# A change to a kernel

A Trainium2 kernel in Tile. Each change is traced through the code before it is run; then its result is given, and at the end why.

## The inputs

From the reference program:

~~~python
D_MODEL = 2048
BATCH = 1
SEQ = 256
DEPTH = 1
HEAD_DIM = 128
N_ATT_HEADS = D_MODEL // (2 * HEAD_DIM)
N_RET_HEADS = D_MODEL // (2 * HEAD_DIM)
D_ATT = N_ATT_HEADS * HEAD_DIM
D_RET = N_RET_HEADS * HEAD_DIM
D_MIX = D_ATT + D_RET
D_IN_PROJ = 3 * D_ATT + 4 * D_RET
DILATED_PATTERNS = ((128, 1), (512, 4), (2048, 16))
RET_CHUNK = 128
D_FF = -(-(8 * D_MODEL) // (3 * 256)) * 256
EPS = 1e-6
kernel_name = 'hybrid_dilated_attn_retention_block'
_drawn_inputs = setup_inputs
def setup_inputs(seed: int = 0) -> dict:
    key = jax.random.key(seed)
    ks = jax.random.split(key, 16)
    f32 = jnp.float32
    nrm = lambda k, shape, scale: jax.random.normal(k, shape, f32) * scale
    gain = lambda k, shape: 1.0 + 0.01 * jax.random.normal(k, shape, f32)
    base = np.log(-np.log(1.0 - 2.0 ** (-5.0 - np.arange(N_RET_HEADS)))).astype(np.float32)
    base = jnp.asarray(base)[None, :]
    return {
        'x': jax.random.normal(ks[0], (BATCH, SEQ, D_MODEL), f32),
        'norm_mix_w': gain(ks[1], (DEPTH, D_MODEL)),
        'w_in': nrm(ks[2], (DEPTH, D_MODEL, D_IN_PROJ), D_MODEL ** -0.5),
        'ret_decay_fwd': base + 0.05 * jax.random.normal(ks[3], (DEPTH, N_RET_HEADS), f32),
        'ret_decay_bwd': base + 0.05 * jax.random.normal(ks[4], (DEPTH, N_RET_HEADS), f32),
        'ret_norm_w': gain(ks[5], (DEPTH, D_RET)),
        'w_out': nrm(ks[6], (DEPTH, D_MIX, D_MODEL), D_MIX ** -0.5),
        'norm_ffn_w': gain(ks[7], (DEPTH, D_MODEL)),
        'w_gate': nrm(ks[8], (DEPTH, D_MODEL, D_FF), D_MODEL ** -0.5),
        'w_up': nrm(ks[9], (DEPTH, D_MODEL, D_FF), D_MODEL ** -0.5),
        'w_down': nrm(ks[10], (DEPTH, D_FF, D_MODEL), D_FF ** -0.5),
        'norm_final_w': gain(ks[11], (D_MODEL,)),
    }
def setup_inputs(seed=0):
    import zlib
    import numpy as np
    out = dict(_drawn_inputs(seed))
    spreads = {}
    factors = {'norm_mix_w': 5.845, 'ret_norm_w': 8.0, 'norm_ffn_w': 8.0, 'norm_final_w': 5.812}
    for name, (base, spread) in spreads.items():
        noise = np.random.default_rng([zlib.crc32(name.encode()), seed]).standard_normal(out[name].shape)
        drawn = base * np.exp(spread * noise) if base else spread * noise
        out[name] = __import__('jax').numpy.asarray(drawn.astype(out[name].dtype))
    for name, factor in factors.items():
        out[name] = (out[name] * factor).astype(out[name].dtype)
    return out
~~~

## The kernel

This version passes the check below.

~~~python
import math
from contextlib import ExitStack
import concourse.bass as bass
import concourse.tile as tile
from concourse import mybir
from concourse._compat import with_exitstack
from concourse.masks import make_identity
F32 = mybir.dt.float32
F32R = mybir.dt.float32r
AF = mybir.ActivationFunctionType
ALU = mybir.AluOpType
AX = mybir.AxisListType
P = 128
D = 2048
S = 256
DH = 128
NH = 8
FF = 5632
EPS = 1e-6
KT = D // P
NB = 512
SCALE = DH ** -0.5
NEG = -1e30
GROUPS = ((0, 4, 4), (4, 8, 4), (8, 11, 2))
INPUT = (((0, 0), (1, 0)), ((2, 0), (2, 1)), ((0, 1), (1, 1)), ((3, 0), (4, 0)), ((5, 0), (6, 0)), ((3, 1), (4, 1)), ((5, 1), (6, 1)))
KIND_IN = ("in0", "in1", "in", "in_c", "in_c", "in_c", "in_c")
AHEAD = 3
MAIN = "1a 5a H 2a C T 3a C 6a C 7a 1b C 4a 5b C 2b 6b C 7b M C C 3b 4b"
ORDERS = {
    "in0": "C C C C N C C C C C C C C C C C C",
    "in1": "1a 5a C 2a C 3a C H C T C T C 6a C 7a M C C 4a C C C",
    "in": "1a 5a H C 2a C T 3a C T C 6a C 7a M C C C 4a C C C C",
    "in_c": "C H C T C T C C C C C C C C C C C C C",
    "out0": "1a 5a H C 2a T C 6a 7a M C 3a C 4a C C C C C C C C",
    "out1": "1a 5a 2a C 3a C T 6a C 7a C M C 4a C T C C C C C C",
    "gu_first": "1a 5a 2a C T C C T C 3a 6a C 7a C 4a M C C C C C C",
    "main": MAIN,
    "short": "1a 5a H 2a C T 3a C 6a C 7a C M C 4a C C C",
    "final": "1a 5a 2a C 3a C 6a C 7a M C 4a K K K K Z",
}
def steps_of(kind):
    out, k = [], 4 * sum(w[0] == "1" for w in ORDERS[kind].split())
    for w in ORDERS[kind].split():
        if w in "CK":
            out.append((w, k))
            k += 1
        elif w[0].isdigit():
            out.append((int(w[0]), "ab".index(w[1])))
        else:
            out.append((w, 0))
    return out
def tiles_of(kind):
    out = []
    for what, n in steps_of(kind):
        if what in ("C", "K"):
            out.append(n)
        else:
            out += [(n, r, c) for r, c in {1: [(0, 0), (0, 1), (1, 1)], 2: [(1, 0)]}.get(what, [])]
    return out
def kinds_gu():
    out = []
    for lo, hi, _ in GROUPS:
        out.append(["gu_first" if fb == 0 else "main" for fb in range(lo, hi)])
    return out
def kinds_dn():
    return [["short", "final"] if s == 2 else ["main", "main"] for _, _, s in GROUPS]
@with_exitstack
def encoder_layer(ctx: ExitStack, tc: tile.TileContext, xT, x, gains, gain_f, decay, tab, bias, w_st, y):
    nc = tc.nc
    const = ctx.enter_context(tc.tile_pool(name="const", bufs=1))
    rawp = ctx.enter_context(tc.tile_pool(name="rawp", bufs=1))
    wsp = ctx.enter_context(tc.tile_pool(name="wsp", bufs=5))
    actp = ctx.enter_context(tc.tile_pool(name="actp", bufs=24))
    resp = ctx.enter_context(tc.tile_pool(name="resp", bufs=4))
    tmp = ctx.enter_context(tc.tile_pool(name="tmp", bufs=8))
    psm = ctx.enter_context(tc.tile_pool(name="banks", bufs=8, space=bass.MemoryType.PSUM))
    flat = "p f t -> p (f t)"
    homes = {"c": 3, "22": 3, "12": 2, "t": 1}
    def atile(name, home=None, dtype=F32R):
        if home:
            return rawp.tile([P, 2, 2, S], dtype, tag=f"raw{home}", name=name, bufs=homes[home])
        return actp.tile([P, 2, 2, S], dtype, tag="act", name=name)
    def ttile(name):
        return tmp.tile([P, 2, S], F32, tag="tmp", name=name)
    def ps1(name):
        return psm.tile([P, 2 * S], F32, tag="psm", name=name)
    def halves(ps):
        return ps.rearrange("p (i t) -> p i t", i=2)
    zero = actp.tile([P, NB], F32R, tag="act", name="zero")
    nc.gpsimd.memset(zero.bitcast(F32), 0.0)
    nw = const.tile([P, 2 * KT + NH], F32, name="nw")
    nc.scalar.dma_start(nw, gains)
    ident = const.tile([P, P], F32, name="ident")
    make_identity(nc, ident)
    mean_h = const.tile([P, 1], F32, name="mean_h")
    nc.gpsimd.memset(mean_h, 1.0 / DH)
    mhalf = const.tile([P, 4], F32, name="mhalf")
    nc.gpsimd.memset(mhalf, -0.5)
    rates = const.tile([P, 2 * NH], F32, name="rates")
    r1 = const.tile([P, 2], F32, name="r1")
    r2 = const.tile([P, 2], F32, name="r2")
    facs = const.tile([P, 2], F32, name="facs")
    sums_x, sums_h, sums_y = (const.tile([P, 2, 4], F32, name=f"sums_{n}") for n in "xhy")
    queue, later, soon, slots, stream = {}, [], [], ([], []), []
    def ch(ins):
        ins = ins.ins
        if ins.engine in queue:
            tc.add_manual_dep(
                ins, queue[ins.engine].name,
                mybir.DependencyInfo(mybir.DependencyClass.NoSync, mybir.DependencyReason.DATA), reason="stream",
            )
        queue[ins.engine] = ins
    def copy(out, src, func=AF.Copy, **kw):
        ch(nc.scalar.activation(out, src, func, **kw))
    def tt(out, x, y, op):
        ch(nc.vector.tensor_tensor(out, x, y, op=op))
    def stt(out, x, s, y, op0, op1):
        ch(nc.vector.scalar_tensor_tensor(out, x, s, y, op0=op0, op1=op1))
    def halved(to, src):
        copy(to[:, :, 0, :], src)
        tt(to[:, :, 1, :], src, to[:, :, 0, :].bitcast(F32), ALU.subtract)
    def weighed(to, src, w):
        for f in range(2):
            copy(to[:, f, 0, :], src[:, f, :], scale=w[:, f:f + 1])
            stt(to[:, f, 1, :], src[:, f, :], w[:, f:f + 1], to[:, f, 0, :].bitcast(F32), ALU.mult, ALU.subtract)
    def plus(out, other):
        if len(out.shape) == 3:
            out, other = (t.rearrange("p n c -> p (n c)") for t in (out, other))
        ch(nc.gpsimd.dma_start(out, other, accum_op=ALU.add))
    def pair_sums(t, name):
        s = ttile(f"s_{name}")
        a11, a21, a12, a22 = (t[:, f, i * P:(i + 1) * P] for f in range(2) for i in range(2))
        s5, s2, s3, s4 = (s[:, f, i * P:(i + 1) * P] for f in range(2) for i in range(2))
        a = atile(f"sa_{name}")
        def add():
            for out, p, q, op in ((s5, a22, a21, ALU.subtract), (s2, a11, s5, ALU.add),
                                  (s3, a11, a21, ALU.subtract), (s4, a12, s2, ALU.subtract)):
                tt(out, p, q, op)
        later.extend([add, lambda: halved(a, s)])
        return a
    def square(out, src, func=AF.Square, **kw):
        copy(out, src, func, **kw)
    def factor(f, sums):
        ch(nc.vector.tensor_reduce(f, sums, axis=AX.X, op=ALU.add))
        ch(nc.vector.tensor_scalar(f, f, 1.0 / D, EPS, op0=ALU.mult, op1=ALU.add))
        ch(nc.gpsimd.tensor_tensor(f, f, mhalf[:, :f.shape[1]], op=ALU.pow))
    tiles = iter([w_st[i] for i in range(w_st.shape[0])])
    class Block:
        def __init__(self, name, kind, a, sa, end, hooks=(), parts=None, need=None):
            self.name, self.a, self.sa, self.end, self.hooks = name, a, sa, end, {k: list(v) for k, v in dict(hooks).items()}
            self.parts, self.need, self.fine = parts, need, need is not None
            self.banks, self.raws, self.begun, self.left, self.kept, self.share = {}, {}, set(), {}, [], {}
            self.steps = steps_of(kind)
            for what, n in self.steps:
                for r in {"C": (2, 3, 4, 8), "K": (2, 3), "Z": ()}.get(what, (what,) if isinstance(what, int) else ()):
                    self.left[r] = self.left.get(r, 0) + (3 if what in ("C", "K") else 6)
                if what == "K":
                    for r in (4, 8):
                        self.left[r] += 3
            stream.extend((self, what, n) for what, n in self.steps)
        def bank(self, r):
            if r not in self.banks:
                self.banks[r] = ps1(f"p{r}_{self.name}")
            return self.banks[r]
        def products(self, *rxw):
            for pairs in (((0, 0), (1, 0)), ((0, 1),)):
                for r, x, w in rxw:
                    for u, v in pairs:
                        self.left[r] -= 1
                        ch(nc.tensor.matmul(self.bank(r), x[u], w[v], start=r not in self.begun, stop=self.left[r] == 0))
                        self.begun.add(r)
        def done(self, *rs):
            for r in rs:
                if self.left[r] == 0:
                    i, n = {2: (0, 0), 3: (0, 1), 4: (1, 0), 8: (1, 1)}[r]
                    self.end(self, i, n, self.banks[r])
                    self.left[r] = -1
        def quarter(self, src, q):
            f, i = divmod(q, 2)
            return [src[:, f, u, i * P:(i + 1) * P] for u in range(2)]
        def raw(self, home):
            return rawp.tile([P, 2, NB], F32, tag=f"raw{home}", name=f"raw{home}_{self.name}", bufs=homes[home])
        def load(self, home):
            raw = self.raw(home)
            nc.sync.dma_start(raw, next(tiles).rearrange("p (n c) -> p n c", c=NB))
            return raw
        def halve(self, raw):
            ws = wsp.tile([P, 2, 2, NB], F32R, tag="ws", name=f"ws_{self.name}")
            halved(ws, raw)
            return ws
        def prepare(self, what, m):
            if self.need:
                for p in ([m // 2] if what == "C" else [2 * m, 2 * m + 1]):
                    self.need(p)
            if what == "C" and self.fine:
                self.fine = False
                raw, src = self.raw("c"), next(tiles)
                ws = wsp.tile([P, 2, 2, NB], F32R, tag="ws", name=f"ws_{self.name}")
                for n in range(2):
                    nc.sync.dma_start(raw[:, n], src[:, n * NB:(n + 1) * NB])
                    copy(ws[:, n, 0], raw[:, n])
                    tt(ws[:, n, 1], raw[:, n], ws[:, n, 0].bitcast(F32), ALU.subtract)
                return ws
            if what == "C":
                return self.halve(self.load("c"))
            if what == "K":
                raw = self.load("c")
                out = []
                for n in range(2):
                    ws = actp.tile([P, 2, NB], F32R, tag="act", name=f"wl_{m}_{n}")
                    copy(ws[:, 0], raw[:, n])
                    tt(ws[:, 1], raw[:, n], ws[:, 0].bitcast(F32), ALU.subtract)
                    out.append(ws)
                return out
            if what == 1:
                r11, r12, r22 = (self.load(h) for h in ("c", "12", "22"))
                ws = self.halve(r11)
                t1 = self.raw("t")
                tt(t1, r11, r12, ALU.add)
                plus(r12, r22)
                for r, t in ((5, t1), (6, t1), (7, r12), (3, r22)):
                    self.raws[m, r] = t
                return ws
            if what == 2:
                self.raws[m, 2] = self.raws[m, 4] = self.load("22")
            ws = self.halve(self.raws[m, what])
            if what == 5:
                tt(self.raws[m, 5], self.raws[m, 5], self.raws[m, 3], ALU.add)
            elif what == 2:
                plus(self.raws[m, 2], self.raws[m, 6])
            return ws
        def classical(self, ws, k, i, n):
            return (2, 3, 4, 8)[2 * i + n], self.quarter(self.a[k // 2], 2 * (k % 2) + i), ws[n]
        def run(self, what, m, ws):
            if what == "M":
                self.mid()
            elif what == "C":
                ws = [[ws[:, q, v] for v in range(2)] for q in range(2)]
                each = [self.classical(ws, m, i, n) for i in range(2) for n in range(2)]
                if self.left[2] == 3:
                    for one in each:
                        self.products(one)
                else:
                    self.products(*each)
                self.done(2, 3, 4, 8)
            elif what == "K":
                self.kept.append((m, [[w[:, v] for v in range(2)] for w in ws]))
                self.products(*(self.classical(self.kept[-1][1], m, 0, n) for n in range(2)))
                self.done(2, 3)
            elif what == "Z":
                for n in range(2):
                    for k, w in self.kept:
                        self.products(self.classical(w, k, 1, n))
                    self.done((4, 8)[n])
            elif isinstance(what, int):
                src, q = {1: (self.a, 0), 2: (self.a, 2), 3: (self.sa, 3), 4: (self.a, 3),
                          5: (self.sa, 0), 6: (self.sa, 1), 7: (self.sa, 2)}[what]
                self.products(*((what, self.quarter(src[2 * m + u], q), [ws[:, u, v] for v in range(2)]) for u in range(2)))
                if what in (2, 3, 4):
                    self.done(what)
            elif self.hooks.get(what):
                self.hooks[what].pop(0)()
        def mid(self):
            b = self.banks
            p1, u, w, z = (ttile(f"part{n}_{self.name}").rearrange(flat) for n in range(4))
            self.share = {(0, 0): p1, (1, 0): u, (0, 1): w, (1, 1): z}
            v = ttile(f"v_{self.name}").rearrange(flat)
            copy(p1, b[1])
            tt(v, p1, b[6], ALU.subtract)
            stt(w, b[5], -1.0, v, ALU.mult, ALU.subtract)
            tt(u, b[7], v, ALU.add)
            tt(z, w, b[7], ALU.subtract)
            if self.parts == "mid":
                self.add_parts()
        def add_parts(self):
            for (i, n), t in self.share.items():
                plus(ht[self.q + n][:, i], t)
    def turned(t, p, name):
        pt = halves(ps1(f"pt_{name}{p}"))
        for f in range(2):
            for i in range(2):
                ch(nc.tensor.transpose(pt[:, f, i * P:(i + 1) * P], t(i)[:, (2 * p + f) * P:(2 * p + f + 1) * P], ident))
        return pt
    def turn(t, name, dst, w=None, sums=None, home=None):
        for p in range(2):
            pt = turned(t, p, name)
            a = atile(f"{name}_{p}", home)
            c = len(dst)
            dst.append(a)
            if sums is None:
                soon.append(lambda a=a, pt=pt, c=c: halved(a, pt) if w is None else weighed(a, pt, w[:, 2 * c:2 * c + 2]))
                continue
            o = ttile(f"o_{name}{p}")
            def take(a=a, pt=pt, c=c, o=o):
                if w is None:
                    copy(o, pt)
                else:
                    for f in range(2):
                        copy(o[:, f], pt[:, f], scale=w[:, 2 * c + f:2 * c + f + 1])
                halved(a, o)
            soon.append(take)
            sums.append(pair_sums(o, f"{name}_{p}"))
    def end_take(block, i, n, bank):
        block.share[i, n] = ttile(f"part{i}{n}_{block.name}").rearrange(flat)
        copy(block.share[i, n], bank)
    def end_scaled(block, i, n, bank):
        r = r1[:, i:i + 1]
        if block.values and n == 0:
            v = atile(f"v_{i}_{block.name}").rearrange("p a b t -> p (a b t)").rearrange("p (u c) -> p u c", u=2)
            copy(v[:, 0], bank, scale=r)
            stt(v[:, 1], bank, r, v[:, 0].bitcast(F32), ALU.mult, ALU.subtract)
            v_r[i, block.half] = v
        else:
            block.share[i, n] = ttile(f"part{i}{n}_{block.name}").rearrange(flat)
            copy(block.share[i, n], bank, scale=r)
    def end_share(block, i, n, bank):
        tt(block.share[i, n], bank, block.share[i, n], ALU.add)
    n1, n1_sums = [None] * (KT // 2), [None] * 2
    def need(p):
        if n1[p] is not None:
            return
        t = ttile(f"x_{p}")
        w = nw[:, 2 * p:2 * p + 2]
        n1[p] = atile(f"n1_{p}")
        if p < 2:
            nc.sync.dma_start(t, xT[p])
            for f in range(2):
                copy(t[:, f], t[:, f], scale=w[:, f:f + 1])
            halved(n1[p], t)
            n1_sums[p] = pair_sums(t, f"n1_{p}")
        else:
            for f in range(2):
                nc.sync.dma_start(t[:, f], xT[p][:, f])
            weighed(n1[p], t, w)
    def measure_x():
        got = []
        def fetch(q, i):
            got.append((q, i, ttile(f"xs{q}{i}").rearrange(flat)))
            ch(nc.gpsimd.dma_start(got[-1][2], x[q][:, i]))
        def take():
            q, i, o = got.pop(0)
            square(o, o, accum_out=sums_x[:, i, q:q + 1])
        for n in range(10):
            later.append(lambda n=n: (n < 8 and fetch(*divmod(n, 2)), n > 1 and take()))
            later.append(lambda: None)
    q_a, k_a, q_r, k_r, v_a, v_r, g_r = [], [], [], [], {}, {}, []
    mixed, mixed_sums = [None] * (KT // 2), []
    tables = []
    def load_tables():
        tables.append(resp.tile([P, 2, 2, S], F32, tag="res", name="tabs"))
        nc.sync.dma_start(tables[0], tab)
        nc.sync.dma_start(rates, decay.partition_broadcast(P))
        copy(rates, rates, AF.Exp)
    def scaled(block, *ns):
        for n in ns:
            for i in range(2):
                copy(block.share[i, n], block.share[i, n], scale=r1[:, i:i + 1])
    def values(block, n, dst, first):
        for i in range(2):
            v = actp.tile([P, 2, NB], F32R, tag="act", name=f"v{first}_{i}_{block.name}")
            t, r = block.share[i, n], r1[:, i:i + 1]
            copy(v[:, 0], t, scale=r)
            stt(v[:, 1], t, r, v[:, 0].bitcast(F32), ALU.mult, ALU.subtract)
            dst[i, first] = v
    def scores(q, k, f, name):
        ps = halves(ps1(f"ps_{name}"))
        for i in range(2):
            qh, ql = (q[:, f, u, i * P:(i + 1) * P] for u in range(2))
            for n, (a, b) in enumerate(((qh, k[:, f, 0, :]), (qh, k[:, f, 1, :]), (ql, k[:, f, 0, :]))):
                ch(nc.tensor.matmul(ps[:, i, :], a, b, start=n == 0, stop=n == 2))
        return ps
    def mix_values(v, j, pp, name):
        ps = halves(ps1(f"ps_{name}"))
        for f, p in enumerate(pp):
            c = (2 * j + f) % 4 * P
            for i in range(2):
                vh, vl = (v[i, j // 2][:, u, c:c + P] for u in range(2))
                for n, (a, b) in enumerate(((vh, p[:, i, 0, :]), (vh, p[:, i, 1, :]), (vl, p[:, i, 0, :]))):
                    ch(nc.tensor.matmul(ps[:, f, :], a, b, start=i + n == 0, stop=i == 1 and n == 2))
        return ps
    def attention(j):
        s, st, pp, ps, o = {}, {}, [None] * 2, {}, []
        def fetch(f):
            if f == 0:
                s[2] = resp.tile([P, 2, 2, S], F32, tag="res", name=f"s{j}")
            s[f] = s[2][:, f]
            ch(nc.gpsimd.dma_start(s[f], bias[2 * j + f]))
        def score(f):
            ps[f] = scores(q_a[j], k_a[j], f, f"sa{2 * j + f}")
        def top(f):
            stt(s[f], ps[f], SCALE, s[f], ALU.mult, ALU.add)
            st[f] = tmp.tile([P, 6], F32, tag="st", name=f"st{2 * j + f}", bufs=4)
            ch(nc.vector.tensor_reduce(st[f][:, 0:2], s[f], axis=AX.X, op=ALU.max, negate=True))
        def expo(f):
            for i in range(2):
                copy(s[f][:, i, :], s[f][:, i, :], AF.Exp, bias=st[f][:, i:i + 1], accum_out=st[f][:, 2 + i:3 + i])
        def norm(f):
            ch(nc.vector.reciprocal(st[f][:, 4:6], st[f][:, 2:4]))
            for i in range(2):
                ch(nc.vector.tensor_scalar(s[f][:, i, :], s[f][:, i, :], st[f][:, 4 + i:5 + i], None, op0=ALU.mult))
        def turn_p(f):
            ps[f] = halves(ps1(f"pt{2 * j + f}"))
            for i in range(2):
                for u in range(2):
                    ch(nc.tensor.transpose(ps[f][:, i, u * P:(u + 1) * P], s[f][:, u, i * P:(i + 1) * P], ident))
        def parts(f):
            pp[f] = atile(f"p{2 * j + f}")
            halved(pp[f], ps[f])
        def mix():
            ps[2] = mix_values(v_a, j, pp, f"oa{j}")
        def take():
            o.append(ttile(f"om{j}"))
            copy(o[0], ps[2])
            mixed[j] = atile(f"ma{j}")
            halved(mixed[j], o[0])
            if j < 2:
                mixed_sums.append(pair_sums(o[0], f"ma{j}"))
        return [([(fetch, 0), (fetch, 1)], []), ([], []), ([], [(score, 0)]), ([(top, 0)], [(score, 1)]), ([(expo, 0), (top, 1)], []),
                ([(norm, 0), (expo, 1)], []), ([(norm, 1)], [(turn_p, 0)]), ([(parts, 0)], [(turn_p, 1)]),
                ([(parts, 1)], []), ([], [(mix,)]), ([(take,)], [])]
    kept = {}
    def retention_scores(j):
        d, ps = [None] * 3, [None] * 2
        kept[j] = [None] * 2
        def decays(f):
            h = 2 * j + f
            if f == 0:
                d[2] = atile(f"d{j}", "22" if j % 2 else "t", F32)
            d[f] = d[2][:, f]
            copy(d[f], tables[0][:, 0], scale=rates[:, h:h + 1])
            stt(d[f], tables[0][:, 1], rates[:, NH + h:NH + h + 1], d[f], ALU.mult, ALU.add)
        def expo(f):
            copy(d[f], d[f], AF.Exp)
        def score(f):
            ps[f] = scores(k_r[j], q_r[j], f, f"sr{2 * j + f}")
        def weigh(f):
            stt(d[f], ps[f], SCALE, d[f], ALU.mult, ALU.mult)
        def parts(f):
            kept[j][f] = atile(f"r{2 * j + f}")
            halved(kept[j][f], d[f])
        return [([(decays, 0)], []), ([(expo, 0), (decays, 1)], [(score, 0)]), ([(weigh, 0), (expo, 1)], [(score, 1)]),
                ([(parts, 0), (weigh, 1)], []), ([(parts, 1)], [])]
    def retention_mix(j):
        t = {}
        def mix():
            t["ps"] = mix_values(v_r, j, kept[j], f"or{j}")
        def take():
            t["o"], sq = ttile(f"ort{j}"), ttile(f"orq{j}")
            copy(t["o"], t["ps"])
            square(sq, t["ps"])
            t["sq"] = sq.rearrange(flat)
        def measure():
            t["pm"] = ps1(f"pm_r{j}")
            for n in range(4):
                ch(nc.tensor.matmul(t["pm"][:, n:n + 1], t["sq"][:, n * P:(n + 1) * P], mean_h, start=True, stop=True))
        def root():
            t["c"] = tmp.tile([P, 4], F32, tag="ms", name=f"ms_r{j}", bufs=2)
            ch(nc.vector.tensor_scalar(t["c"], t["pm"][:, :4], EPS, None, op0=ALU.add))
            ch(nc.gpsimd.tensor_tensor(t["c"], t["c"], mhalf, op=ALU.pow))
        def spread():
            t["pr"] = ps1(f"pr_r{j}")
            for n in range(4):
                ch(nc.tensor.transpose(t["pr"][:, n * P:(n + 1) * P], t["c"][:, n:n + 1].to_broadcast([P, P]), ident))
        def weigh():
            o = t["o"]
            tt(o, o, halves(t["pr"]), ALU.mult)
            for f in range(2):
                w = nw[:, 2 * KT + 2 * j + f:2 * KT + 2 * j + f + 1]
                stt(o[:, f], o[:, f], w, g_r[j][:, f], ALU.mult, ALU.mult)
        def close():
            mixed[NH // 2 + j] = atile(f"mr{j}")
            halved(mixed[NH // 2 + j], t["o"])
        return [([], [(mix,)]), ([(take,)], []), ([], [(measure,)]), ([(root,)], []), ([], [(spread,)]), ([(weigh,)], []), ([(close,)], [])]
    def side_by_side(line, apart, *chains):
        for n in range(max(apart * k + len(c) for k, c in enumerate(chains))):
            here = [c[n - apart * k] for k, c in enumerate(chains) if 0 <= n - apart * k < len(c)]
            slots[line].append(tuple([step for c in here for step in c[e]] for e in range(2)))
    def slot(line, open_banks):
        if not line:
            return
        own, pe = line[0]
        while own:
            step, *args = own.pop(0)
            step(*args)
        if pe and not open_banks:
            return
        for step, *args in pe:
            step(*args)
        line.pop(0)
    def gates(block, half):
        g = resp.tile([P, 2, 2, S], F32, tag="res", name=f"g{half}")
        for p in range(2):
            pt = turned(lambda i: block.share[i, 1], p, f"g{half}")
            soon.append(lambda p=p, pt=pt: copy(g[:, p], pt, AF.Silu))
            g_r.append(g[:, p])
    def many(*steps):
        def run():
            for step, *args in steps:
                step(*args)
        return run
    prev = None
    for b, sections in enumerate(INPUT + ((None, None),)):
        hooks = {}
        if b == 0:
            hooks = {"N": [measure_x]}
        else:
            (sec, half), _ = INPUT[b - 1]
            if sec in (0, 3):
                q, k = (q_a, k_a) if sec == 0 else (q_r, k_r)
                more = {1: [], 3: [(side_by_side, 0, 5, attention(2), attention(3))],
                        4: [(load_tables,), (side_by_side, 1, 3, retention_scores(0), retention_scores(1))],
                        6: [(side_by_side, 1, 3, retention_scores(2), retention_scores(3))]}[b]
                hooks = {"H": [many(*([(factor, r1, sums_x)] if b == 1 else []), *([(scaled, prev, 0, 1)] if sec == 0 else []))],
                         "T": [many((turn, lambda i, c=prev: c.share[i, 0], f"q{b}", q, None, None, "12" if sec else None)),
                               many((turn, lambda i, c=prev: c.share[i, 1], f"k{b}", k, None, None, "22" if sec else None), *more)]}
            elif sec == 2:
                hooks = {"H": [many((later.append, lambda c=prev: values(c, 0, v_a, 0)),
                                    (later.append, lambda c=prev: values(c, 1, v_a, 1)),
                                    (side_by_side, 0, 5, attention(0), attention(1)))]}
            else:
                hooks = {"H": [many()],
                         "T": [many((gates, prev, half), (side_by_side, 1, 1, retention_mix(2 * half), retention_mix(2 * half + 1)))]}
        if sections[0] is not None:
            prev = Block(f"in{b}", KIND_IN[b], n1, n1_sums, end_take if b == 0 else end_share if b < 3 else end_scaled, hooks,
                         need=None if b else need)
            (sec, prev.half), _ = sections
            prev.values = sec == 5
    into_out = hooks
    ht = []
    n2, n2_sums = [], []
    def load_residual(*js):
        for j in js:
            ht.append(resp.tile([P, 2, NB], F32, tag="res", name=f"ht{j}"))
            nc.sync.dma_start(ht[j], x[j])
    def square_ht(sums, q, i):
        square(ttile(f"q{q}_{i}").rearrange(flat), ht[q][:, i], accum_out=sums[:, i, q:q + 1])
    def end_out(block, i, n, bank):
        o = ht[block.q + n][:, i]
        tt(o, bank, o, ALU.add)
        later.append(lambda: square_ht(sums_h, block.q + n, i))
    def turn_n2(j):
        turn(lambda i: ht[j][:, i], f"n2_{j}", n2, nw[:, KT:2 * KT], n2_sums if j < 2 else None)
    for nb in range(2):
        if nb == 0:
            hooks = dict(into_out)
            hooks["H"] = [many((hooks["H"][0],), (load_residual, 0, 1))]
        else:
            hooks = {"T": [many((turn_n2, 0), (load_residual, 2, 3)), many((turn_n2, 1))]}
        b = Block(f"o{nb}", f"out{nb}", mixed, mixed_sums, end_out, hooks, parts="mid")
        b.q = 2 * nb
    def gate(block):
        if block.first:
            factor(r2, sums_h)
        for i in range(2):
            g = block.share[i, 0]
            copy(g, g, AF.Silu, scale=r2[:, i:i + 1])
        for i in range(2):
            g = block.share[i, 0]
            stt(g, block.share[i, 1], r2[:, i:i + 1], g, ALU.mult, ALU.mult)
    gl = []
    def load_gain():
        for i in range(2):
            t = actp.tile([P, 2, NB], F32, tag="act", name=f"gl{i}")
            nc.sync.dma_start(
                t, gain_f[i * 2 * NB:(i + 1) * 2 * NB].partition_broadcast(P).rearrange("p (n c) -> p n c", c=NB)
            )
            gl.append(t)
    def end_dn(block, i, n, bank):
        o = ht[block.q + n][:, i]
        tt(o, bank, o, ALU.add)
        block.ended += 1
        if not block.last:
            if block.ended == 4:
                block.add_parts()
            return
        if block.q == 0:
            later.append(lambda: square_ht(sums_y, n, i))
            later.append(lambda: tt(o, o, gl[0][:, n], ALU.mult))
            return
        square_ht(sums_y, block.q + n, i)
        if n == 1:
            f = facs[:, i:i + 1]
            factor(f, sums_y[:, i])
            for n in range(2):
                o = ht[n][:, i]
                copy(o, o, scale=f)
                nc.scalar.dma_start(y[i][:, n * NB:(n + 1) * NB], o)
                o = ht[2 + n][:, i]
                stt(o, o, f, gl[1][:, n], ALU.mult, ALU.mult)
                nc.sync.dma_start(y[i][:, (2 + n) * NB:(3 + n) * NB], o)
    for g, (lo, hi, s) in enumerate(GROUPS):
        h2, s2 = [], []
        hooks = {}
        for fb, kind in zip(range(lo, hi), kinds_gu()[g]):
            if fb == 0:
                hooks = {"T": [lambda: turn_n2(2), lambda: turn_n2(3)]}
            b = Block(f"gu{fb}", kind, n2, n2_sums, end_share, hooks)
            b.first = fb == 0
            def turn_h(b=b, h2=h2, s2=s2, keep=2 * (fb - lo) < s, fb=fb):
                turn(lambda i: b.share[i, 0], f"h2_{fb}", h2, sums=s2 if keep else None)
            hooks = {"H": [lambda b=b: gate(b)], "T": [turn_h]}
        last = g == len(GROUPS) - 1
        for nb, kind in enumerate(kinds_dn()[g]):
            if last and nb == 0:
                hooks["H"] = [lambda h=hooks["H"][0]: (h(), load_gain())]
            b = Block(f"d{g}_{nb}", kind, h2, s2, end_dn, hooks, "mid" if last else "end")
            b.q, b.last, b.ended = 2 * nb, last, 0
            hooks = {}
    work = [i for i, (_, what, _) in enumerate(stream) if what in ("C", "K") or isinstance(what, int)]
    ready, done = {}, 0
    for i, (b, what, m) in enumerate(stream):
        done += i in work
        for k in work[:done + AHEAD]:
            if k >= i and k not in ready:
                c, w, n = stream[k]
                ready[k] = c.prepare(w, n)
        if i == 0:
            for n in range(8):
                ch(nc.tensor.matmul(b.bank(2), zero[:, :P], zero, start=n == 0, stop=False))
            b.begun.add(2)
        due, soon[:] = soon[:], []
        b.run(what, m, ready.get(i))
        if i not in work:
            soon[:0] = due
            continue
        for step in due:
            step()
        if later:
            later.pop(0)()
        if what == "C" or b.share:
            coming = [w for c, w, _ in stream[i + 1:i + 5] if c is b]
            for line in slots:
                slot(line, 6 not in coming and "M" not in coming and coming)
    assert not later and not soon and not any(slots)
def _bias(np):
    t = np.arange(S)[:, None]
    s = np.arange(S)[None, :]
    away = np.abs(t - s)
    count = (away <= 64).astype(np.int64) + (away % 4 == 0) + (away % 16 == 0)
    lnc = np.where(count > 0, np.log(np.maximum(count, 1)), NEG).astype(np.float32)
    full = np.stack([lnc - np.float32(2.0 ** -(h + 1)) * away.astype(np.float32) for h in range(NH)])
    return np.ascontiguousarray(full.reshape(NH, 2, P, S).transpose(0, 2, 1, 3))
def _tables(np):
    t = np.arange(S)[:, None]
    s = np.arange(S)[None, :]
    full = np.stack([-np.maximum(s - t, 0), -np.maximum(t - s, 0)]).astype(np.float32)
    return np.ascontiguousarray(full.reshape(2, 2, P, S).transpose(2, 0, 1, 3))
def kernel(**inputs):
    import numpy as np
    import concourse.bacc as bacc
    from concourse.bass_utils import run_bass_kernel_spmd as run
    def by_feature(w):
        return np.ascontiguousarray(w.reshape(-1, P).T)
    g = {k: np.asarray(v) for k, v in inputs.items()}
    w_st = []
    def stream(kind, w):
        for key in tiles_of(kind):
            if isinstance(key, tuple):
                m, r, c = key
                w_st.append(w[2 * m:2 * m + 2, r, :, c].transpose(1, 0, 2))
            else:
                w_st.append(w[key // 2, key % 2])
    w_in = g["w_in"][0].reshape(-1, 2, P, 7, 2, NB)
    for b, sections in enumerate(INPUT):
        stream(KIND_IN[b], np.stack([w_in[:, :, :, sec, half] for sec, half in sections], 3))
    out = g["w_out"][0].reshape(-1, 2, P, 2, 2, NB)
    for nb in range(2):
        stream(f"out{nb}", out[:, :, :, nb])
    gate_up = np.stack([g[n][0].reshape(-1, 2, P, FF // NB, NB) for n in ("w_gate", "w_up")], 4)
    down = g["w_down"][0].reshape(-1, 2, P, 2, 2, NB)
    for (lo, hi, _), gus, dns in zip(GROUPS, kinds_gu(), kinds_dn()):
        for fb, kind in zip(range(lo, hi), gus):
            stream(kind, gate_up[:, :, :, fb])
        for nb, kind in enumerate(dns):
            stream(kind, down[2 * lo:2 * hi, :, :, nb])
    arrays = {
        "xT": np.ascontiguousarray(g["x"][0].T.reshape(KT // 2, 2, P, S).transpose(0, 2, 1, 3)),
        "x": np.ascontiguousarray(g["x"][0].reshape(2, P, 4, NB).transpose(2, 1, 0, 3)),
        "gains": np.concatenate([by_feature(g[n][0]) for n in ("norm_mix_w", "norm_ffn_w", "ret_norm_w")], 1),
        "gain_f": g["norm_final_w"],
        "decay": np.concatenate([g["ret_decay_fwd"][0], g["ret_decay_bwd"][0]]),
        "tab": _tables(np),
        "bias": _bias(np),
        "w_st": np.stack(w_st).reshape(-1, P, 2 * NB),
    }
    nc = bacc.Bacc("TRN2", target_bir_lowering=False, num_devices=1)
    args = [nc.dram_tensor(f"in_{k}", a.shape, F32, kind="ExternalInput").ap() for k, a in arrays.items()]
    out = nc.dram_tensor("out_y", (2, P, D), F32, kind="ExternalOutput").ap()
    with tile.TileContext(nc) as tc:
        encoder_layer(tc, *args, out)
    r = run(nc, [{f"in_{k}": a for k, a in arrays.items()}], core_ids=[0])
    return r.results[0]["out_y"].reshape(1, S, D)
~~~

## The check

Each version is built for the chip and then run in the instruction-level simulator with its race detector on. The run must end, and the outputs must be finite and agree with the reference within bounds. A version can fail by a data race, a semaphore race, a deadlock, NaN or inf, wrong values, a read of memory that it has not written, or a refusal by the build. The simulator fills memory that was never written with NaN and refuses most reads of bytes that still belong to an earlier tile. Tile gives a tile its slot at its first write; tiles of one tag take their slots in the order in which the code first writes them, while other ready work may be reordered; a deadlock over slots is found when the kernel is built.

## Change 1, to the kernel above

~~~diff
--- before.py
+++ after.py
@@ -27,8 +27,8 @@
 AHEAD = 3
 MAIN = "1a 5a H 2a C T 3a C 6a C 7a 1b C 4a 5b C 2b 6b C 7b M C C 3b 4b"
 ORDERS = {
-    "in0": "C C C C N C C C C C C C C C C C C",
-    "in1": "1a 5a C 2a C 3a C H C T C T C 6a C 7a M C C 4a C C C",
+    "in0": "C C C C N C C C C C C C N C C C C C",
+    "in1": "1a 5a C 2a C 3a C C 6a C 7a M C H C C T C T 4a C C C",
     "in": "1a 5a H C 2a C T 3a C T C 6a C 7a M C C C 4a C C C C",
     "in_c": "C H C T C T C C C C C C C C C C C C C",
     "out0": "1a 5a H C 2a T C 6a 7a M C 3a C 4a C C C C C C C C",
@@ -101,6 +101,7 @@
     r2 = const.tile([P, 2], F32, name="r2")
     facs = const.tile([P, 2], F32, name="facs")
     sums_x, sums_h, sums_y = (const.tile([P, 2, 4], F32, name=f"sums_{n}") for n in "xhy")
+    nc.scalar.activation(mhalf, mhalf, AF.Copy)
     queue, later, soon, slots, stream = {}, [], [], ([], []), []
     def ch(ins):
         ins = ins.ins
@@ -144,11 +145,12 @@
         ch(nc.vector.tensor_reduce(f, sums, axis=AX.X, op=ALU.add))
         ch(nc.vector.tensor_scalar(f, f, 1.0 / D, EPS, op0=ALU.mult, op1=ALU.add))
         ch(nc.gpsimd.tensor_tensor(f, f, mhalf[:, :f.shape[1]], op=ALU.pow))
+    led = []
     tiles = iter([w_st[i] for i in range(w_st.shape[0])])
     class Block:
-        def __init__(self, name, kind, a, sa, end, hooks=(), parts=None, need=None):
+        def __init__(self, name, kind, a, sa, end, hooks=(), parts=None, opens=False):
             self.name, self.a, self.sa, self.end, self.hooks = name, a, sa, end, {k: list(v) for k, v in dict(hooks).items()}
-            self.parts, self.need, self.fine = parts, need, need is not None
+            self.parts, self.opens = parts, opens
             self.banks, self.raws, self.begun, self.left, self.kept, self.share = {}, {}, set(), {}, [], {}
             self.steps = steps_of(kind)
             for what, n in self.steps:
@@ -182,25 +184,34 @@
             return rawp.tile([P, 2, NB], F32, tag=f"raw{home}", name=f"raw{home}_{self.name}", bufs=homes[home])
         def load(self, home):
             raw = self.raw(home)
-            nc.sync.dma_start(raw, next(tiles).rearrange("p (n c) -> p n c", c=NB))
+            load = nc.sync.dma_start(raw, next(tiles).rearrange("p (n c) -> p n c", c=NB))
+            if self.opens or not led:
+                ch(load)
+            if not self.opens:
+                led.append(self)
             return raw
         def halve(self, raw):
             ws = wsp.tile([P, 2, 2, NB], F32R, tag="ws", name=f"ws_{self.name}")
             halved(ws, raw)
             return ws
         def prepare(self, what, m):
-            if self.need:
-                for p in ([m // 2] if what == "C" else [2 * m, 2 * m + 1]):
-                    self.need(p)
-            if what == "C" and self.fine:
-                self.fine = False
+            if self.opens and m == 0:
                 raw, src = self.raw("c"), next(tiles)
                 ws = wsp.tile([P, 2, 2, NB], F32R, tag="ws", name=f"ws_{self.name}")
                 for n in range(2):
-                    nc.sync.dma_start(raw[:, n], src[:, n * NB:(n + 1) * NB])
+                    ch(nc.sync.dma_start(raw[:, n], src[:, n * NB:(n + 1) * NB]))
+                fetch_x(1)
+                part_x(0, 0)
+                for n in range(2):
                     copy(ws[:, n, 0], raw[:, n])
                     tt(ws[:, n, 1], raw[:, n], ws[:, n, 0].bitcast(F32), ALU.subtract)
                 return ws
+            if self.opens:
+                raw = self.load("c")
+                if m % 2 == 0 and m < KT - 2:
+                    fetch_x(m // 2 + 1)
+                part_x(m // 2, m % 2)
+                return self.halve(raw)
             if what == "C":
                 return self.halve(self.load("c"))
             if what == "K":
@@ -301,7 +312,9 @@
             soon.append(take)
             sums.append(pair_sums(o, f"{name}_{p}"))
     def end_take(block, i, n, bank):
-        block.share[i, n] = ttile(f"part{i}{n}_{block.name}").rearrange(flat)
+        if not block.kept:
+            block.kept += [resp.tile([P, 2, NB], F32, tag="res", name=f"part{k}_{block.name}") for k in range(2)]
+        block.share[i, n] = block.kept[i][:, n]
         copy(block.share[i, n], bank)
     def end_scaled(block, i, n, bank):
         r = r1[:, i:i + 1]
@@ -315,23 +328,23 @@
             copy(block.share[i, n], bank, scale=r)
     def end_share(block, i, n, bank):
         tt(block.share[i, n], bank, block.share[i, n], ALU.add)
-    n1, n1_sums = [None] * (KT // 2), [None] * 2
-    def need(p):
-        if n1[p] is not None:
-            return
-        t = ttile(f"x_{p}")
-        w = nw[:, 2 * p:2 * p + 2]
-        n1[p] = atile(f"n1_{p}")
-        if p < 2:
-            nc.sync.dma_start(t, xT[p])
-            for f in range(2):
-                copy(t[:, f], t[:, f], scale=w[:, f:f + 1])
-            halved(n1[p], t)
-            n1_sums[p] = pair_sums(t, f"n1_{p}")
-        else:
-            for f in range(2):
-                nc.sync.dma_start(t[:, f], xT[p][:, f])
-            weighed(n1[p], t, w)
+    xt, n1, n1_sums = {}, [], []
+    def fetch_x(p):
+        xt[p] = ttile(f"x_{p}")
+        ch(nc.sync.dma_start(xt[p], xT[p]))
+    def part_x(p, f):
+        w = nw[:, 2 * p + f:2 * p + f + 1]
+        if f == 0:
+            n1.append(atile(f"n1_{p}"))
+        copy(n1[p][:, f, 0], xt[p][:, f], scale=w)
+        stt(n1[p][:, f, 1], xt[p][:, f], w, n1[p][:, f, 0].bitcast(F32), ALU.mult, ALU.subtract)
+    def sums_n1():
+        for p in range(2):
+            t = ttile(f"xw_{p}")
+            def weigh(p=p, t=t):
+                tt(t, n1[p][:, :, 0].bitcast(F32), n1[p][:, :, 1].bitcast(F32), ALU.add)
+            later.append(weigh)
+            n1_sums.append(pair_sums(t, f"n1_{p}"))
     def measure_x():
         got = []
         def fetch(q, i):
@@ -340,9 +353,8 @@
         def take():
             q, i, o = got.pop(0)
             square(o, o, accum_out=sums_x[:, i, q:q + 1])
-        for n in range(10):
-            later.append(lambda n=n: (n < 8 and fetch(*divmod(n, 2)), n > 1 and take()))
-            later.append(lambda: None)
+        for n in range(11):
+            later.append(lambda n=n: (n < 8 and fetch(*divmod(n, 2)), n > 2 and take()))
     q_a, k_a, q_r, k_r, v_a, v_r, g_r = [], [], [], [], {}, {}, []
     mixed, mixed_sums = [None] * (KT // 2), []
     tables = []
@@ -502,7 +514,8 @@
     for b, sections in enumerate(INPUT + ((None, None),)):
         hooks = {}
         if b == 0:
-            hooks = {"N": [measure_x]}
+            fetch_x(0)
+            hooks = {"N": [sums_n1, measure_x]}
         else:
             (sec, half), _ = INPUT[b - 1]
             if sec in (0, 3):
@@ -522,7 +535,7 @@
                          "T": [many((gates, prev, half), (side_by_side, 1, 1, retention_mix(2 * half), retention_mix(2 * half + 1)))]}
         if sections[0] is not None:
             prev = Block(f"in{b}", KIND_IN[b], n1, n1_sums, end_take if b == 0 else end_share if b < 3 else end_scaled, hooks,
-                         need=None if b else need)
+                         opens=b == 0)
             (sec, prev.half), _ = sections
             prev.values = sec == 5
     into_out = hooks
~~~

### Trace

1. The hunks, in order.
- ORDERS: "in0" gains a second `N`; "in1" moves `H`, `T`, `T` behind `M`.
- An unchained ScalarE copy of `mhalf` onto itself.
- `led`; `need` becomes `opens`.
- `load`: the in0 loads and the first later load are chained on the Sync queue.
- `prepare`: in0 fetches `xT` pairs (tag "tmp", 8 slots) and fills `n1` one half per step.
- `end_take`: in0's results move from "tmp" to two "res" tiles (4 slots, [128,2,512] fp32, 4 KiB per partition).
- `fetch_x`, `part_x`, `sums_n1` replace `need`.
- `measure_x`: 11 entries of `later` instead of 20.
- `fetch_x(0)` before the blocks; hooks `N` = `sums_n1`, `measure_x`.

2. Step counts. "in0" has 4+7+5 = 16 `C`, k = 0..15, equal to `KT`. "in1" has 12 `C` from k = 4. The host uses the same `tiles_of`. In the new "in1" the tile consumers are 1a, 2a and the `C`s in stream order, so the weight stream stays aligned.

3. The `mhalf` copy reads bytes set by `memset(mhalf, -0.5)` and writes the same value. It is the same tile, so Tile orders it after the memset and before the `pow` reads.

4. `prepare` in in0. Stream index 0 has done = 1 and prepares m = 0..3.
- m=0: `fetch_x(1)`, `part_x(0,0)`.
- m=1: `part_x(0,1)`.
- m=2: `fetch_x(2)`, `part_x(1,0)`.
- m=12: `fetch_x(7)`; m=14 fails `m < KT - 2` and uses `xt[7]`.

`classical` for k reads `a[k//2]`, f = k%2, which `part_x(k//2, k%2)` wrote in `prepare(k)`. At most three `xt` tiles are live. Sync-queue chaining follows program order and adds no cycle.

5. `later` through in0. Index 4 is the first `N`; C0..C3 have run and m ≤ 6 is prepared, so `n1[0]` and `n1[1]` are complete. Six entries are queued: weigh0, add0, halve0, weigh1, add1, halve1. They pop after C4..C9 (indices 5..10). weigh rebuilds high+low, the weighted x up to rounding. The sums are first read at 5a of in1, long afterwards.

The second `N` is index 12. Entries n=0..4 pop after C11..C15. In in1, n=5..10 pop after 1a, 5a, C, 2a, C, 3a. The last `take` (n=10, the eighth) therefore precedes `H` and its `factor(r1, sums_x)`. Takes n=3..10 consume fetches 0..7 in order.

6. `end_take` uses `block.kept`. Does it clash with the `K` use? "in0" has no `K` or `Z`, so the list is free. `kept[i][:, n]` is [128,512], matching the bank. Both tiles are written at C15. `scaled` and `turned` index `share[i, n]` as 2-D [128,512], which it still is.

7. "res" slots. part0 and part1 are released after the two `T` transposes in in1. The attention `s0`, `s1` tiles come in in2's slots, after `H` of in2. No more than four are live.

8. "tmp" slots in in1. The `xs` tiles are transient: up to four are live around n=3..7, and all are read by n=10, after 3a. `mid` then writes p1, v, w, u, z, which is five of eight. `turn` here has `sums=None` and takes no "tmp" tile. This is why the results left "tmp", and the count fits.

9. PSUM banks in in1 (8 slots, tag "psm"), in the order 1a 5a C 2a C 3a C C 6a C 7a M.
- At C15 in0 holds banks 2, 3, 4, 8 until the ScalarE copies of `end_take`. Those need only "res" slots, which are free.
- 1a takes p1, 5a takes p5, the first `C` takes p2, p3, p4, p8: six.
- 6a and 7a take p6 and p7: eight.
- `M` reads b1, b5, b6, b7 and frees four.
- The first `T` takes two `pt` banks (six). Their `halved` runs from `soon` after the next work step, since `due` is restored on non-work steps.
- The second `T` takes two more, at most eight.

No bank waits on an instruction chained behind it.

10. Accumulation counts. In "in1" left[2] = 36+6. It drops by 3 per `C` and by 6 at 2a. The last `C` finds `self.left[2] == 3`; bank 4 has had 4a three steps before, so its count is also 3. All four end at the last `C`, after `M` has filled `share`, which `end_share` reads. In in0, left = 48, and the zero matmuls on bank 2 are untouched.

11. Prepare order with `AHEAD = 3`. The relative order of the integer steps in "in1" is 1, 5, 2, 3, 6, 7, 4, as before. `plus(raws[2], raws[6])` follows the add made in prepare 5, and prepare 4 reads the result later. Is a sum read before `n1_sums` exists? `self.sa` is the list object filled at index 4 and read at run time in in1.

The raw "22" slots hold r22 and raws[2], two of three. `turn` for b=1 passes home `None` because sec is 0. "ws" has 5 slots; four are prepared at a time, and each waits only on earlier matmuls.

12. "act" slots (24). `zero` is freed after the first matmuls. n1 takes 8 and the sums 2; q and k of block 0 take 4, now written later than before. They are first read by `attention(0)`, queued at `H` of in2, after both `T` and the `soon` steps of in1 (second `T`, then 4a runs its halves). The peak does not grow.

13. `H` in in1 scales in0's shares by `r1` before the first `T` transposes them; all three are chained or ordered by tile dependence. In in2, `values` uses `r1` later still. New operands: `part_x` repeats the `weighed` forms, with SBUF inputs starting at partition 0. weigh's `tensor_tensor` has two [128,2,256] strided fp32 views in SBUF and an SBUF output. No pool grows: "res" was already 4 KiB per slot.

14. `later` empties in in1 at 3a, before in2 appends `values`, so the final assert is unaffected.

15. No fault was found. The riskiest new access is the read of `sums_x` at the moved `H`, closed by `range(11)` finishing after 3a. Next is the full eight-bank count before `M`, closed by `mid` needing only five "tmp" slots. The forecast is a pass.

Verdict before the run: it passes the check (chance of passing: 85 in 100).

### Result

The version passed the check.

## Why change 1 passed

A near version read memory that it had not written, or went out of bounds:

~~~text
RuntimeError: Attempt to read data for sbuf tensor sa_n1_0_367 (id: 63) accessed memory that's uninitialized
~~~

From that version to this one:

~~~diff
--- before.py
+++ after.py
@@ -28,5 +28,5 @@
 MAIN = "1a 5a H 2a C T 3a C 6a C 7a 1b C 4a 5b C 2b 6b C 7b M C C 3b 4b"
 ORDERS = {
-    "in0": "C C C C C C C C C C C N C C C C C",
+    "in0": "C C C C N C C C C C C C N C C C C C",
     "in1": "1a 5a C 2a C 3a C C 6a C 7a M C H C C T C T 4a C C C",
     "in": "1a 5a H C 2a C T 3a C T C 6a C 7a M C C C 4a C C C C",
@@ -516,5 +516,5 @@
         if b == 0:
             fetch_x(0)
-            hooks = {"N": [many((measure_x,), (sums_n1,))]}
+            hooks = {"N": [sums_n1, measure_x]}
         else:
             (sec, half), _ = INPUT[b - 1]
~~~

The weakest place is the first read of `n1_sums`, at `5a` of "in1". The rule comes from the code: `pair_sums` only queues its work, and `later.pop(0)()` traces one entry after each work step. The `halved(a, s)` entry that writes `sa_n1_0` must therefore be popped before `5a` issues its matmuls.

Here `"N": [sums_n1, measure_x]` and the early `N`, after four `C`, keep this right. The six entries of `sums_n1` pop after C4..C9, and `5a` comes after C15 and `1a`. The second `N` queues the 11 entries of `measure_x`, which pop after C11..C15, 1a, 5a, C, 2a, C and 3a, ahead of the `H` that runs `factor` on `sums_x`.

The near version has one `N`, after eleven `C`, with `many((measure_x,), (sums_n1,))`. The queue then holds 17 entries, `measure_x` first, and the write of `sa_n1_0` is the 14th. Only six pop before `5a`: five after C11..C15 and one after `1a`. `5a` reads `src[2 * m + u]` with `u = 0` first, which is `sa_n1_0`, the tensor that the message names as uninitialized. The message does not name the reader; the count makes the `5a` matmul the likely one.

On a chip. No chip run of this version is shown, and a pass in the simulator leaves that open.

The trace in hindsight. Step 5 decided it: its count of `later` puts the six `sums_n1` entries after C4..C9, before `5a`, and the last `take` after 3a, before `H`. Step 15 ranked the `sums_x` read as riskiest, while the near run broke at the `n1_sums` read that step 5 had closed. Step 11 closed that read on the list being filled, which the near version also satisfied; the popped write is what counts. Step 12's "The peak does not grow" came without a full slot count, and step 8's "This is why" guessed at motive. The pass settles the slot and bank doubts of steps 7 to 9 and 12 for this build.

To carry over. When a change moves a hook that queues deferred writes onto a list drained one entry per step, count the pops between the hook and the first reader of each tile, including entries that other hooks queued ahead. A tile handle that already exists does not mean its write has been traced.
